# A change to a kernel

A Trainium2 kernel in raw Bass for eight cores. Each change is traced through the code before it is run; then its result is given, and at the end why.

## The inputs

From the reference program:

~~~python
D_MODEL = 1024
BATCH = 4
SEQ = 8192
DEPTH = 1
HEAD_DIM = 64
ATTN_HEADS = 8
KV_HEADS = 2
Q_PER_KV = ATTN_HEADS // KV_HEADS
WINDOW = 128
BLOCK = 128
ATTN_WIDTH = ATTN_HEADS * HEAD_DIM
KV_WIDTH = KV_HEADS * HEAD_DIM
POOL_WINDOWS = (2, 4, 8, 16)
POOL_GROUPS = len(POOL_WINDOWS)
POOL_WIDTH = D_MODEL - ATTN_WIDTH
POOL_GROUP_DIM = POOL_WIDTH // POOL_GROUPS
MIX_WIDTH = ATTN_WIDTH + POOL_WIDTH
IN_WIDTH = ATTN_WIDTH + 2 * KV_WIDTH + POOL_WIDTH
D_FF = ((8 * D_MODEL // 3 + 127) // 128) * 128
N_MOD = 9
ALPHA = (2.0 * DEPTH) ** 0.25
BETA = (8.0 * DEPTH) ** -0.25
LN_EPS = 1e-5
NEG_INF = -1e30
kernel_name = "hybrid_swa_sink_pool_macaron_deepnorm_adaln"
def setup_inputs(seed: int = 0) -> dict:
    key = jax.random.key(seed)
    ks = jax.random.split(key, 24)
    L, D, F = DEPTH, D_MODEL, D_FF
    nrm = lambda k, shape, s: jax.random.normal(k, shape, jnp.float32) * s
    col_scale = jnp.concatenate([
        jnp.ones((ATTN_WIDTH + KV_WIDTH,), jnp.float32),
        jnp.full((KV_WIDTH + POOL_WIDTH,), BETA, jnp.float32)])
    return {
        "x": nrm(ks[0], (BATCH, SEQ, D), 1.0),
        "c": nrm(ks[1], (BATCH, D), 1.0),
        "w_ada": nrm(ks[2], (L, D, N_MOD * D), 0.5 * D ** -0.5),
        "b_ada": nrm(ks[3], (L, N_MOD * D), 0.02),
        "ffn1_w_gate": nrm(ks[4], (L, D, F), D ** -0.5),
        "ffn1_w_up": nrm(ks[5], (L, D, F), BETA * D ** -0.5),
        "ffn1_w_down": nrm(ks[6], (L, F, D), BETA * F ** -0.5),
        "ln1_g": 1.0 + nrm(ks[7], (L, D), 0.02),
        "ln1_b": nrm(ks[8], (L, D), 0.02),
        "w_in": nrm(ks[9], (L, D, IN_WIDTH), D ** -0.5) * col_scale,
        "attn_sinks": nrm(ks[10], (L, ATTN_HEADS), 0.5),
        "pool_w_mix": nrm(ks[11], (L, POOL_GROUPS, POOL_GROUP_DIM, POOL_GROUP_DIM), POOL_GROUP_DIM ** -0.5),
        "pool_scale": 1.0 + nrm(ks[12], (L, POOL_WIDTH), 0.1),
        "w_out": nrm(ks[13], (L, MIX_WIDTH, D), BETA * MIX_WIDTH ** -0.5),
        "ln2_g": 1.0 + nrm(ks[14], (L, D), 0.02),
        "ln2_b": nrm(ks[15], (L, D), 0.02),
        "ffn2_w_gate": nrm(ks[16], (L, D, F), D ** -0.5),
        "ffn2_w_up": nrm(ks[17], (L, D, F), BETA * D ** -0.5),
        "ffn2_w_down": nrm(ks[18], (L, F, D), BETA * F ** -0.5),
        "ln3_g": 1.0 + nrm(ks[19], (L, D), 0.02),
        "ln3_b": nrm(ks[20], (L, D), 0.02),
    }
~~~

## The kernel

This version passes the check below. Parts that the changes do not touch are left out, as marked.

~~~python
import numpy as np
import ml_dtypes
from contextlib import ExitStack
import concourse.bass as bass
import concourse.mybir as mybir
from concourse.bass_utils import run_bass_kernel_spmd
F32 = mybir.dt.float32
BF16 = mybir.dt.bfloat16
U16 = mybir.dt.uint16
ALU = mybir.AluOpType
AF = mybir.ActivationFunctionType
AX = mybir.AxisListType
D = 1024
FF = 2816
NFC = 22
NGRP = 11
SEQ = 8192
TOK_OWN = 4096
NB_ALL = 33
TOK_IN = TOK_OWN + 128
ALPHA = 2.0 ** 0.25
LN_EPS = 1e-5
EPS_POST = LN_EPS / (ALPHA * ALPHA)
NEG = -1e30
POOL_WINDOWS = (2, 4, 8, 16)
ENG = ("pe", "act", "dve", "pool", "sp")
class Buf:
    def __init__(self, name, lo=None, hi=None):
        self.name = name
        self.lo, self.hi = lo, hi
        self.last_w = None
        self.readers = {}
        self.over = ()
        self.one = False
class Op:
    __slots__ = ("eng", "fn", "reads", "writes", "dur", "dma", "nbytes", "waits", "lag", "soft")
    def __init__(self, eng, fn, reads=(), writes=(), dur=0.1, dma=None, nbytes=0, waits=(), lag=0.0):
        self.lag = lag
        self.soft = 0.0
        self.eng, self.fn, self.dur, self.dma, self.nbytes, self.waits = eng, fn, dur, dma, nbytes, waits
        self.reads, self.writes = reads, writes
class Prog:
    def __init__(self, nc, es):
        self.nc, self.es = nc, es
        self.sems = {e: es.enter_context(nc.semaphore("s_" + e)) for e in ENG}
        self.cnt = {e: 0 for e in ENG}
        self.dcnt = {}
        self.q = {e: [] for e in ENG}
        self.waited = {e: {} for e in ENG}
        self.fin = {}
        self.free_at = {e: 0.0 for e in ENG}
        self.dma_at = {e: 0.0 for e in ENG}
        self.sw = []
        self.bufs = []
    def new_sem(self, name):
        self.sems[name] = self.es.enter_context(self.nc.semaphore(name))
        self.dcnt[name] = 0
        return name
    def buf(self, name, lo=None, hi=None):
        b = Buf(name, lo, hi)
        if lo is not None:
            b.over = [o for o in self.bufs if o.lo < hi and lo < o.hi]
            for o in b.over:
                o.over = list(o.over) + [b]
            self.bufs.append(b)
        return b
    def needs(self, op):
        need = {}
        def add(ev):
            if ev is not None and need.get(ev[0], 0) < ev[1]:
                need[ev[0]] = ev[1]
        for b in op.reads:
            add(b.last_w)
            if b.one:
                for kv in b.readers.items():
                    add(kv)
        for b in op.writes:
            add(b.last_w)
            for kv in b.readers.items():
                add(kv)
            for o in b.over:
                add(o.last_w)
                for kv in o.readers.items():
                    add(kv)
        for ev in op.waits:
            add(ev)
        return need
    def start(self, op):
        t = max(self.free_at[op.eng], op.soft)
        for ev in self.needs(op).items():
            if ev[0] == op.eng:
                continue
            f = self.fin[ev] + 0.1
            if op.lag and ev[0] not in ENG:
                f += op.lag
            if f > t:
                t = f
        return t
    def emit(self, op):
        t = self.start(op)
        eng = op.eng
        for b in op.reads:
            assert b.last_w is not None, b.name
        wl = []
        for k, v in self.needs(op).items():
            if k == eng and eng == "pe":
                continue
            if self.waited[eng].get(k, 0) >= v:
# ... lines 109 to 111 left out
        if op.dma is not None:
            self.dcnt[op.dma] += 16
            ev = (op.dma, self.dcnt[op.dma])
            if eng == "pool":
                if len(self.sw) >= 16:
                    t = max(t, self.sw[-16])
                self.free_at[eng] = t + 0.9
            else:
                self.free_at[eng] = t + 0.4
            t0 = max(self.dma_at[eng], t)
            busy = any(self.dma_at[o] > t0 for o in ENG if o != eng)
            self.dma_at[eng] = t0 + op.nbytes / (150e3 if busy else 285e3)
            self.fin[ev] = self.dma_at[eng] + 2.5
            if eng == "pool":
                self.sw.append(self.fin[ev])
        else:
            self.cnt[eng] += 1
            ev = (eng, self.cnt[eng])
            self.free_at[eng] = t + op.dur
            self.fin[ev] = t + op.dur + (0.2 if eng == "pe" else 0.05)
        self.q[eng].append((wl, op.fn, ev))
        for b in op.reads:
            if b.readers.get(ev[0], 0) < ev[1]:
                b.readers[ev[0]] = ev[1]
        for b in op.writes:
            b.last_w = ev
            b.readers = {}
        return ev
    def flush(self, block):
        qs, sems = self.q, self.sems
        def mk(eng):
            def body(e):
                for wl, fn, ev in qs[eng]:
                    for k, v in wl:
                        e.wait_ge(sems[k], v)
                    ins = fn(e)
                    ins.then_inc(sems[ev[0]], 1 if ev[0] in ENG else 16)
            return body
        block.tensor(mk("pe"))
        block.scalar(mk("act"))
        block.vector(mk("dve"))
        block.gpsimd(mk("pool"))
        block.sync(mk("sp"))
class Ring:
    gives = 0
    def __init__(self, items):
        self.free = list(items)
    def take(self):
        return self.free.pop(0) if self.free else None
    def give(self, x):
        self.free.append(x)
        Ring.gives += 1
class Sched:
    def __init__(self, P):
        self.P = P
        self.live = []
        self.flags = set()
        self.last = None
    def spawn(self, gen, prio):
        self.live.append([gen, None, prio])
        Ring.gives += 1
    def run(self):
        P = self.P
        while self.live:
            moved = True
            while moved:
                moved = False
                before = (len(self.flags), Ring.gives)
                for s in list(self.live):
                    if s[1] is None:
# ... lines 182 to 185 left out
                        except StopIteration:
                            self.live.remove(s)
                            moved = True
                moved = moved or before != (len(self.flags), Ring.gives)
            best = None
            for s in self.live:
                if s[1] is None or any(b.last_w is None for b in s[1].reads):
                    continue
                k = (round(P.start(s[1]), 2), s[2])
# ... lines 195 to 207 left out
def build_program():
    nc = bass.Bass("TRN2", target_bir_lowering=False)
    def din(name, shape, dt=F32):
        return nc.dram_tensor(name, list(shape), dt, kind="ExternalInput").ap()
# ... lines 212 to 229 left out
    out_c = nc.dram_tensor("out_c", [TOK_OWN, D], F32, kind="ExternalOutput").ap()
    scr_gu = nc.dram_tensor("scr_gu", [NGRP, 128, 8, 2, 256], BF16).ap()
    scr_d = nc.dram_tensor("scr_d", [2, 3, 128, 8, 512], BF16).ap()
    scr_win = nc.dram_tensor("scr_win", [128, 8, 1280], BF16).ap()
    scr_woa = nc.dram_tensor("scr_woa", [128, 4, D], BF16).ap()
    scr_wmo = nc.dram_tensor("scr_wmo", [128, 4, D], BF16).ap()
    scr_x1 = nc.dram_tensor("scr_x1", [TOK_IN, D], F32).ap()
    with ExitStack() as es:
        P = Prog(nc, es)
        S = Sched(P)
        flags = S.flags
        arena = es.enter_context(nc.sbuf_tensor("t_arena", [128, 207872 // 2], BF16))
        def view(lo, shape, dt=BF16):
            n = 1
            for s in shape:
                n *= s
            nb = n * (4 if dt == F32 else 2)
            ap = arena[:, lo // 2:(lo + nb) // 2]
            if dt != BF16:
                ap = ap.bitcast(dt)
            if len(shape) == 2:
                ap = ap.rearrange("p (a b) -> p a b", b=shape[1])
            elif len(shape) == 3:
                ap = ap.rearrange("p (a b c) -> p a b c", b=shape[1], c=shape[2])
            return ap
        class Tile:
            def __init__(self, name, lo, shape, dt=BF16):
                n = 1
                for s in shape:
                    n *= s
                self.ap = view(lo, shape, dt)
                self.buf = P.buf(name, lo, lo + n * (4 if dt == F32 else 2))
                self.name = name
                self.sem_name = None
                self.ring = None
            def sem(self):
                if self.sem_name is None:
                    self.sem_name = P.new_sem("d_" + self.name)
                return self.sem_name
        def sb(name, shape, dt=F32):
            return es.enter_context(nc.sbuf_tensor("t_" + name, list(shape), dt))
        G, W, A0, A1 = 0, 90112, 135168, 152064
        H0, H1, X0, N0, L0 = 168960, 175104, 181248, 193536, 199680
        ident = sb("ident_bf", [128, 128], BF16)
        masks = sb("masks", [128, 3, 128], BF16)
        negf = sb("negf", [128, 128])
        negsink = sb("negsink", [128, 8])
        sinkt = sb("sinkt", [128, 8])
        msc = sb("msc", [128, 6, 8])
        biasp = sb("biasp", [128, 72])
        pscale = sb("pscale", [128, 4])
        ct = sb("ct", [128, 8])
        csb = sb("csb", [128, 8], BF16)
        mhalf = sb("mhalf", [128, 4])
        NST = 8
        stt = sb("stt", [128, NST, 16])
        sgt = sb("sg", [128, 2, 384], BF16)
        att_s = sb("att_s", [128, 2, 4, 8])
        print("sbuf bytes remaining/partition:", nc.sbuf_bytes_remaining)
        B_const, B_cs, B_mh = P.buf("const"), P.buf("cs"), P.buf("mhalf")
        B_msc = [P.buf(f"msc{i}") for i in range(6)]
        B_sink = P.buf("sink")
        s_const, s_ct, B_ct = P.new_sem("d_const"), P.new_sem("d_ct"), P.buf("ct")
        ps = [es.enter_context(nc.psum_tensor(f"ps{i}", [128, 512], F32)) for i in range(8)]
        class Bank:
            def __init__(self, i):
                self.f = ps[i]
                self.h = ps[i][:].bitcast(BF16)
                self.buf = P.buf(f"ps{i}")
                self.buf.one = True
        banks = [Bank(i) for i in range(8)]
        FB = Ring(banks[0:4])
        XB = Ring(banks[4:8])
        def take(ring):
            while True:
                x = ring.take()
                if x is not None:
                    return x
                yield None
        def until(*keys):
            while not all(k in flags for k in keys):
                yield None
        st_ring = Ring([(stt[:, i, :], P.buf(f"st{i}")) for i in range(NST)])
        sg_ring = Ring([(sgt[:, i, :], P.buf(f"sg{i}")) for i in range(2)])
        xs1 = [Tile(f"xt{i}", X0 + i * 4096, [1024], F32) for i in range(3)]
        XR = Ring(xs1)
        NR = Ring([Tile(f"n2b{i}", N0 + i * 2048, [1024]) for i in range(3)])
        def dmaq(eng, out, in_, tile_sem, reads=(), writes=(), nbytes=0, waits=()):
            return Op(eng, lambda e: e.dma_start(out=out, in_=in_), reads, writes, 0.1, tile_sem, nbytes, waits)
        def mm_n(n):
            return max(n / 2400.0, 0.065)
        class HT:
            def __init__(self, name, lo):
                self.ap = view(lo, [8, 384])
                self.bufs = [P.buf(f"{name}_{k}", lo + k * 768, lo + (k + 1) * 768) for k in range(8)]
        class AT:
            def __init__(self, name, lo):
                self.ap = view(lo, [NFC, 384])
                self.bufs = [P.buf(f"{name}_{k}", lo + k * 768, lo + (k + 1) * 768) for k in range(NFC)]
        hTs = [HT("hT0", H0), HT("hT1", H1)]
        aTs = [AT("aT0", A0), AT("aT1", A1)]
        def ln_stats(src, B_src, eps):
            st, B_st = yield from take(st_ring)
            for h in range(2):
                yield Op("dve", lambda e, h=h: e.bn_stats(out=st[:, h * 6:h * 6 + 6], in_=src[:, h * 512:(h + 1) * 512]),
                         [B_src], [B_st], 0.69)
            yield Op("dve", lambda e: e.bn_aggr(out=st[:, 12:14], in_=st[:, 0:12]), [B_st], [B_st], 0.21)
            yield Op("dve", lambda e: e.tensor_scalar_add(out=st[:, 14:15], in0=st[:, 13:14], scalar1=eps), [B_st], [B_st], 0.15)
            yield Op("pool", lambda e: e.tensor_tensor(out=st[:, 14:15], in0=st[:, 14:15], in1=mhalf[:, 0:1], op=ALU.pow),
                     [B_st, B_mh], [B_st], 1.0)
            yield Op("dve", lambda e: e.tensor_scalar(out=st[:, 15:16], in0=st[:, 12:13], scalar1=st[:, 14:15], scalar2=-1.0,
                                                      op0=ALU.mult, op1=ALU.mult), [B_st], [B_st], 0.21)
            return st, B_st
        def act_affine(out, src, st, reads, writes, dur=1.24):
            return Op("act", lambda e: e.activation(out=out, in_=src, func=AF.Identity, scale=st[:, 14:15], bias=st[:, 15:16]),
                      reads, writes, dur)
        def mod_block(load, n2, key, keep=None):
            if keep is None:
                x = yield from take(XR)
                yield load(x)
            else:
                x = keep
            st, B_st = yield from ln_stats(x.ap, x.buf, LN_EPS)
            while not n2:
                yield None
            yield act_affine(n2[0].ap, x.ap, st, [x.buf, B_st], [n2[0].buf])
            st_ring.give((st, B_st))
            if keep is None:
                XR.give(x)
            flags.add(key)
        def hT_evac(bk, kcs, T, hT, mi, key, j, r):
            kc = kcs
            out, src = hT.ap[:, kc, 0:T], bk.h[:, j * 384:j * 384 + T]
            sc, bi = msc[:, 2 * mi + 1, kc:kc + 1], msc[:, 2 * mi, kc:kc + 1]
            rd = [bk.buf, B_msc[2 * mi], B_msc[2 * mi + 1]]
            if r % 2 == 0:
                yield Op("act", lambda e: e.activation(out=out, in_=src, func=AF.Identity, scale=sc, bias=bi), rd, [hT.bufs[kc]], 0.68)
            else:
                yield Op("dve", lambda e: e.tensor_scalar(out=out, in0=src, scalar1=sc, scalar2=bi, op0=ALU.mult, op1=ALU.add),
                         rd, [hT.bufs[kc]], 0.55)
            flags.add(key)
        def free_when(ring, item, *keys):
            yield from until(*keys)
            ring.give(item)
        def transposes(n2s, hT, mi, tag, prio):
            T = len(n2s) * 128
            for r in range(4):
                bk = yield from take(XB)
                def tr(e, r=r, bk=bk):
                    for j in range(2):
                        for b, n2 in enumerate(n2s):
                            ins = e.transpose(out=bk.h[:, j * 384 + b * 128:j * 384 + (b + 1) * 128],
                                              in_=n2.ap[:, (2 * r + j) * 128:(2 * r + j + 1) * 128], identity=ident[:])
                    return ins
                yield Op("pe", tr, [n2.buf for n2 in n2s] + [B_const], [bk.buf], 0.07 * 2 * len(n2s))
                for j in range(2):
                    S.spawn(hT_evac(bk, 2 * r + j, T, hT, mi, (tag, "ev", 2 * r + j), j, r), 0)
                S.spawn(free_when(XB, bk, (tag, "ev", 2 * r), (tag, "ev", 2 * r + 1)), 0)
            for n2 in n2s:
                NR.give(n2)
            yield from until(*[(tag, "ev", k) for k in range(8)])
            flags.add(tag + ("hT",))
        def load_block(dram, gb, rd=()):
            def mk(x):
                return dmaq("sp", x.ap, dram[gb * 128:(gb + 1) * 128, :], x.sem(), rd, [x.buf], 524288)
            return mk
        def take_n2(k, box):
            while len(NR.free) < k:
                yield None
            n2s = [NR.take() for _ in range(k)]
            for b, n2 in zip(box, n2s):
                b.append(n2)
            Ring.gives += 1
            return n2s
        def pre_ffn1(t, hT, gate=()):
            yield from until("mh", *gate)
            box = [[] for _ in range(3)]
            for i in range(3):
                S.spawn(mod_block(load_block(x_c, 3 * t + i), box[i], ("n1", t, i)), 2)
            n2s = yield from take_n2(3, box)
            yield from until(*[("n1", t, i) for i in range(3)])
            yield from transposes(n2s, hT, 0, ("t1", t), 2)
        wgu = [Tile(f"wgu{j}", G + j * 8192, [8, 2, 256]) for j in range(NGRP)]
        wd1 = [Tile(f"wd{k}", W + k * 2048, [1024]) for k in range(NFC)]
        def silu_evac(fc, bg, bu, aT, T, key):
            sg, B_sg = yield from take(sg_ring)
            yield Op("act", lambda e: e.activation(out=sg[:, 0:T], in_=bg.f[:, 0:T], func=AF.Silu), [bg.buf], [B_sg], 0.19 + T / 1200)
            FB.give(bg)
            yield Op("dve", lambda e: e.tensor_tensor(out=aT.ap[:, fc, 0:T], in0=bu.f[:, 0:T], in1=sg[:, 0:T], op=ALU.mult),
                     [bu.buf, B_sg], [aT.bufs[fc]], (T + 130) / 960)
            FB.give(bu)
            sg_ring.give((sg, B_sg))
            flags.add(key)
        def ffn_mm(bk, w, gu, s2, hT, T):
            def mm(e):
                for kc in range(8):
                    ins = e.matmul(bk.f[:, 0:T], lhsT=w.ap[:, kc, gu, s2 * 128:(s2 + 1) * 128], rhs=hT.ap[:, kc, 0:T],
                                   start=(kc == 0), stop=(kc == 7))
                return ins
            return Op("pe", mm, [w.buf] + hT.bufs, [bk.buf], 8 * mm_n(T))
        def gateup1(pairs, tag):
            for fc in range(NFC):
                w = wgu[fc // 2]
                for q, (hT, aT) in enumerate(pairs):
                    bg = yield from take(FB)
                    yield ffn_mm(bg, w, 0, fc % 2, hT, 384)
                    bu = yield from take(FB)
                    yield ffn_mm(bu, w, 1, fc % 2, hT, 384)
                    S.spawn(silu_evac(fc, bg, bu, aT, 384, (tag, "aT", q, fc)), 0)
                if fc % 2 == 1:
                    flags.add((tag, "slot", fc // 2))
            flags.add((tag, "gu"))
        def ln_tail(x, lnt, eps, key, store=None):
            st, B_st = yield from ln_stats(x.ap, x.buf, eps)
            yield act_affine(x.ap, x.ap, st, [x.buf, B_st], [x.buf])
            st_ring.give((st, B_st))
            yield Op("dve", lambda e: e.tensor_tensor(out=x.ap, in0=x.ap, in1=lnt[0].ap, op=ALU.mult), [x.buf, lnt[0].buf], [x.buf], 1.23)
            yield Op("pool", lambda e: e.tensor_tensor(out=x.ap, in0=x.ap, in1=lnt[1].ap, op=ALU.add), [x.buf, lnt[1].buf], [x.buf], 2.35)
            if store is not None:
                yield store(x)
                if key[0] == "out":
                    out_events.append(S.last)
                (x.ring or XR).give(x)
            flags.add(key)
        ln1 = [Tile("ln1g", L0, [1024], F32), Tile("ln1b", L0 + 4096, [1024], F32)]
        ln3 = [Tile("ln3g", L0, [1024], F32), Tile("ln3b", L0 + 4096, [1024], F32)]
        ln2 = [Tile("ln2g", G + 65536, [1024], F32), Tile("ln2b", G + 69632, [1024], F32)]
        XH = Ring([Tile("xh1", H1, [1024], F32)])
        for x in XH.free:
            x.ring = XH
        B_x1 = [P.buf(f"x1_{g}") for g in range(NB_ALL)]
        out_events = []
        def load_ln(lnt, i, gate=()):
            yield from until(*gate)
            for k, src in enumerate((lng_d[i], lnb_d[i])):
                yield dmaq("sp", lnt[k].ap, src.partition_broadcast(128), lnt[k].sem(), (), [lnt[k].buf], 524288)
        def add_evac(bk, x, h, key, ring=None):
            yield Op("dve", lambda e: e.tensor_tensor(out=x.ap[:, h * 512:(h + 1) * 512], in0=bk.f[:], in1=x.ap[:, h * 512:(h + 1) * 512],
                                                      op=ALU.add), [bk.buf, x.buf], [x.buf], 0.69)
            (ring or FB).give(bk)
            flags.add(key)
        def res_load(load, box, ring=None):
            x = yield from take(ring or XR)
            yield load(x)
            box.append(x)
        def after(gen, *keys):
            yield from until(*keys)
            yield from gen
        def down_first(aT):
            boxes = [[] for _ in range(3)]
            bks = []
            for i in range(6):
                ring = FB if i < 4 else XB
                bks.append(((yield from take(ring)), ring))
            for fc in range(NFC):
                if fc == NFC // 2:
                    for b in range(3):
                        S.spawn(res_load(load_block(x_c, b), boxes[b]), 2)
                def mm(e, fc=fc):
                    for b in range(3):
                        for h in range(2):
                            ins = e.matmul(bks[2 * b + h][0].f[:], lhsT=aT.ap[:, fc, b * 128:(b + 1) * 128],
                                           rhs=wd1[fc].ap[:, h * 512:(h + 1) * 512], start=(fc == 0), stop=(fc == NFC - 1))
                    return ins
                yield Op("pe", mm, [aT.bufs[fc], wd1[fc].buf], [b[0].buf for b in bks], 6 * mm_n(512))
            for b in range(3):
                while not boxes[b]:
# ... lines 497 to 499 left out
                def store(x, gb=b):
                    return dmaq("sp", scr_x1[gb * 128:(gb + 1) * 128, :], x.ap, x.sem(), [x.buf], [B_x1[gb]], 524288)
                S.spawn(after(ln_tail(boxes[b][0], ln1, EPS_POST, ("x1", b), store), ("ev1", 0, b, 0), ("ev1", 0, b, 1)), 1)
            flags.add(("S0", "down", 0))
        def down1(t, aT, tag):
            for b in range(3):
                gb = 3 * t + b
                box = []
                S.spawn(res_load(load_block(x_c, gb), box, XH if tag == "S9" and b == 1 else XR), 2)
                for h in range(2):
                    bk = yield from take(FB)
                    for part in range(2):
                        def mm(e, part=part, h=h, bk=bk, b=b):
                            for fc in range(part * 11, part * 11 + 11):
                                ins = e.matmul(bk.f[:], lhsT=aT.ap[:, fc, b * 128:(b + 1) * 128], rhs=wd1[fc].ap[:, h * 512:(h + 1) * 512],
                                               start=(fc == 0), stop=(fc == NFC - 1))
                            return ins
                        fcs = range(part * 11, part * 11 + 11)
                        yield Op("pe", mm, [aT.bufs[f] for f in fcs] + [wd1[f].buf for f in fcs], [bk.buf], 11 * mm_n(512))
                    while not box:
                        yield None
                    S.spawn(add_evac(bk, box[0], h, ("ev1", t, b, h)), 0)
                def store(x, gb=gb):
                    return dmaq("sp", scr_x1[gb * 128:(gb + 1) * 128, :], x.ap, x.sem(), [x.buf], [B_x1[gb]], 524288)
                S.spawn(after(ln_tail(box[0], ln1, EPS_POST, ("x1", gb), store), ("ev1", t, b, 0), ("ev1", t, b, 1)), 1)
            flags.add((tag, "down", t))
        def load_small():
            yield Op("dve", lambda e: e.memset(mhalf[:], -0.5), [], [B_mh], 0.1)
            flags.add("mh")
            yield dmaq("act", ct[:], c_c, s_ct, (), [B_ct], 4096)
            lst = [(biasp[:], b_ada), (ident[:], ident_d), (masks[:], masks_d), (negf[:], negf_d), (sinkt[:], sinks_d),
                   (pscale[:], pscale_d)]
            for i, (dst, src) in enumerate(lst):
                yield dmaq("act", dst, src, s_const, (), [], 4096)
            B_const.last_w = (s_const, P.dcnt[s_const])
            flags.add("small")
            yield Op("dve", lambda e: e.tensor_scalar_mul(out=negsink[:], in0=sinkt[:], scalar1=-1.0), [B_const], [B_sink], 0.1)
        def cs_gen():
            yield from until("small")
            yield Op("act", lambda e: e.activation(out=csb[:], in_=ct[:], func=AF.Silu), [B_ct], [B_cs], 1.5)
            flags.add("cs")
        ada0 = [Tile(f"ada0_{k}", A0 + k * 4096, [2, 1024]) for k in range(8)]
        def ada_first():
            bk = yield from take(FB)
            for i in range(8):
                t = ada0[i]
                yield dmaq("pool", t.ap, w_ada[i // 4][2 * (i % 4):2 * (i % 4) + 2].rearrange("k p n -> p k n"), t.sem(), (), [t.buf], 1048576)
            flags.add("ada0_loads")
            yield from until("cs")
            for i in range(8):
                def mm(e, i=i):
                    for k in range(2):
                        kc = 2 * (i % 4) + k
                        for d in range(8):
                            c = (i // 4) * 8 + d
                            ins = e.matmul(bk.f[:, c:c + 1], lhsT=ada0[i].ap[:, k, d * 128:(d + 1) * 128], rhs=csb[:, kc:kc + 1],
                                           start=(i == 0 and k == 0 and d == 0), stop=(i == 7 and k == 1 and d == 7), skip_group_check=True)
                    return ins
                yield Op("pe", mm, [ada0[i].buf, B_cs], [bk.buf], 16 * 0.04)
            for k in range(2):
                yield ada_out(bk, 8 * k, k, k)
            FB.give(bk)
            flags.add("ada0")
        def ada_out(bk, col, sec, slot):
            if slot % 2 == 0:
                return Op("dve", lambda e: e.tensor_tensor(out=msc[:, slot, :], in0=bk.f[:, col:col + 8], in1=biasp[:, sec * 8:sec * 8 + 8],
                                                           op=ALU.add), [bk.buf, B_const], [B_msc[slot]], 0.15)
            return Op("dve", lambda e: e.scalar_tensor_tensor(out=msc[:, slot, :], in0=bk.f[:, col:col + 8], scalar=1.0,
                                                              in1=biasp[:, sec * 8:sec * 8 + 8], op0=ALU.add, op1=ALU.add),
                      [bk.buf, B_const], [B_msc[slot]], 0.15)
        def ada_section(sec, stages, slot=None, gate=None, gate_tile=None, lag=15.0, loaded=False):
            bks = []
            for h in range(1 if gate is None else 2):
                bks.append((yield from take(XB)))
            bk = bks[0]
            n = len(stages)
            def ld(kc):
                t = stages[kc % n]
                return dmaq("pool", t.ap, w_ada[sec][kc], t.sem(), (), [t.buf], 524288)
            for kc in range(0 if loaded else min(n, 8)):
                yield ld(kc)
            for kc in range(8):
                t = stages[kc % n]
                def mm(e, kc=kc, t=t):
                    if gate is not None:
                        for h in range(2):
                            ins = e.matmul(bks[h].f[:], lhsT=csb[:, kc:kc + 1].to_broadcast([128, 128]), rhs=t.ap[:, h * 512:(h + 1) * 512],
                                           start=(kc == 0), stop=(kc == 7))
                        return ins
                    for d in range(8):
                        ins = e.matmul(bk.f[:, d:d + 1], lhsT=t.ap[:, d * 128:(d + 1) * 128], rhs=csb[:, kc:kc + 1],
                                       start=(kc == 0 and d == 0), stop=(kc == 7 and d == 7), skip_group_check=True)
                    return ins
                yield Op("pe", mm, [t.buf, B_cs], [b.buf for b in bks], 8 * 0.04 if gate is None else 0.43, lag=lag)
                if kc + n < 8:
                    yield ld(kc + n)
            if gate is None:
                yield ada_out(bk, 0, sec, slot)
                XB.give(bk)
                flags.add(("msc", slot))
            else:
                yield dmaq("sp", gate_tile.ap, b_ada_r[sec:sec + 1, :].partition_broadcast(128), gate_tile.sem(), (), [gate_tile.buf], 524288)
                for h in range(2):
                    hs = slice(h * 512, (h + 1) * 512)
                    yield Op("dve", lambda e, h=h, hs=hs: e.tensor_tensor(out=gate_tile.ap[:, hs], in0=bks[h].f[:], in1=gate_tile.ap[:, hs], op=ALU.add),
                             [bks[h].buf, gate_tile.buf], [gate_tile.buf], 0.69)
                    XB.give(bks[h])
                flags.add(("gate", gate))
        def fold_op(out, src, gt, scale, rd, wr, lag=10.0):
            return Op("dve", lambda e: e.scalar_tensor_tensor(out=out, in0=src, scalar=scale, in1=gt.ap, op0=ALU.mult, op1=ALU.mult),
                      rd, wr, 1.25, lag=lag)
        g1stage = [Tile(f"g1s{k}", W + 22528 + k * 2048, [1024]) for k in range(8)]
        gate1 = Tile("gate1", L0, [1024], F32)
        wst = [Tile(f"wst{i}", W + 24576 + i * 4096, [1024], F32) for i in range(5)] + [Tile("wst5", L0 + 4096, [1024], F32)]
        WST = (0, 1, 2, 3, 4, 0, 1, 2, 3, 4, 0, 1, 2, 1, 3, 2, 4, 3, 5, 4, -1, 5)
        def gu_load(j):
            return dmaq("pool", wgu[j].ap.rearrange("p k g n -> p k (g n)"), wgu_d[0][j].rearrange("k p n -> p k n"), wgu[j].sem(), (), [wgu[j].buf], 2097152)
        def load_gu1():
            yield from until("ada0_loads")
            for j in range(NGRP):
                if j == 7:
                    flags.add("gu1_some")
                    yield from until("g1loads")
                yield gu_load(j)
        def fold_wd1():
            yield from until("gu1_some", "cs")
            for kc in range(8):
                t = g1stage[kc]
                yield dmaq("pool", t.ap, w_ada[2][kc], t.sem(), (), [t.buf], 524288)
            flags.add("g1loads")
            yield from ada_section(2, g1stage, gate=0, gate_tile=gate1, lag=3.0, loaded=True)
            xs = None
            for k in range(NFC):
                x = wst[WST[k]] if WST[k] >= 0 else (yield from take(XR))
                if WST[k] < 0:
                    xs = x
# ... lines 636 to 641 left out
        def fold_one1(k, x):
            yield dmaq("sp", x.ap, wdn[0][k * 128:(k + 1) * 128, :], x.sem(), (), [x.buf], 524288)
            if k > 0:
                yield from until(("wd1", k - 1))
            yield fold_op(wd1[k].ap, x.ap, gate1, 0.5 / ALPHA, [x.buf, gate1.buf], [wd1[k].buf], 0.0)
            flags.add(("wd1", k))
# ... lines 648 to 658 left out
        def wmix_prep():
            yield dmaq("pool", wmixb.ap, wmix_d.rearrange("g c d -> c g d"), wmixb.sem(), (), [wmixb.buf], 262144)
            bk = yield from take(XB)
            def tr(e):
                for g in range(4):
                    ins = e.transpose(out=bk.h[:, g * 128:(g + 1) * 128], in_=wmixb.ap[:, g, :], identity=ident[:])
                return ins
            yield Op("pe", tr, [wmixb.buf, B_const], [bk.buf], 0.3)
            yield Op("act", lambda e: e.activation(out=wmixT.ap.rearrange("p g n -> p (g n)"), in_=bk.h[:, 0:512], func=AF.Copy),
                     [bk.buf], [wmixT.buf], 0.6)
            XB.give(bk)
        def fold_wout():
            for c in range(4):
                yield dmaq("sp", fst.ap, w_out[c], fst.sem(), (), [fst.buf], 524288)
                yield fold_op(fout.ap, fst.ap, gateb, 1.0 / ALPHA, [fst.buf, gateb.buf], [fout.buf])
                yield dmaq("sp", scr_woa[:, c, :], fout.ap, fout.sem(), [fout.buf], [], 262144)
                B_woa.last_w = S.last
            for g in range(4):
                yield dmaq("sp", fst.ap, w_out[4 + g], fst.sem(), (), [fst.buf], 524288)
                yield Op("dve", lambda e, g=g: e.tensor_scalar(out=fst.ap, in0=fst.ap, scalar1=pscale[:, g:g + 1], scalar2=1.0 / ALPHA,
                                                               op0=ALU.mult, op1=ALU.mult), [fst.buf, B_const], [fst.buf], 0.7, lag=10.0)
                yield fold_op(fout.ap, fst.ap, gateb, 1.0, [fst.buf, gateb.buf], [fout.buf])
                for h in range(2):
                    bk = yield from take(XB)
                    yield Op("pe", lambda e, g=g, h=h, bk=bk: e.matmul(bk.f[:], lhsT=wmixT.ap[:, g, :], rhs=fout.ap[:, h * 512:(h + 1) * 512],
                                                                       start=True, stop=True), [wmixT.buf, fout.buf], [bk.buf], 0.3, lag=4.0)
                    yield Op("act", lambda e, h=h, bk=bk: e.activation(out=wmoo.ap[:, h * 512:(h + 1) * 512], in_=bk.f[:], func=AF.Copy),
                             [bk.buf], [wmoo.buf], 0.6)
                    XB.give(bk)
                yield dmaq("sp", scr_wmo[:, g, :], wmoo.ap, wmoo.sem(), [wmoo.buf], [], 262144)
                B_wmo.last_w = S.last
            flags.add("wout")
        def bg_work():
# ... lines 692 to 704 left out
        def fold_wd2(ln):
            fs, fo = ((fst, fout), (fst2, fout2))[ln]
            for k in range(ln, NFC, 2):
                yield dmaq("sp", fs.ap, wdn[1][k * 128:(k + 1) * 128, :], fs.sem(), (), [fs.buf], 524288)
                yield fold_op(fo.ap, fs.ap, gateb, 0.25 / ALPHA, [fs.buf, gateb.buf], [fo.buf], 6.0)
                yield dmaq("sp", scr_d[:, k // 8, :, k % 8, :].rearrange("h p n -> p h n"), fo.ap.rearrange("p (h n) -> p h n", n=512),
                           fo.sem(), [fo.buf], [], 262144)
                d2_evs[ln] = S.last
            flags.add(f"wd2_{ln}")
        d2_evs = {}
        lanes = [(P.buf(f"lane{i}"), P.new_sem(f"d_lane{i}")) for i in range(2)]
        def casts():
            yield from until(("S0", "down", 1))
# ... lines 718 to 723 left out
            t0 = max(P.free_at.values())
            for i, (dst, src, nb, j) in enumerate(jobs):
                op = dmaq("pool", dst, src, lanes[i % 2][1], (), [], nb)
                op.soft = t0
                t0 += nb / 90e3
# ... lines 729 to 732 left out
        def p1_main():
            yield from until(("t1", 0, "hT"))
            yield from gateup1_gated([(hTs[0], aTs[0]), (hTs[1], aTs[1])], "S0", 0)
            S.spawn(pre_ffn1(2, hTs[0]), 2)
# ... lines 737 to 739 left out
            for t in range(2, 9):
                yield from until(("t1", t, "hT"))
                yield from gateup1([(hTs[0], aTs[0])], ("T", t))
                if t < 8:
                    S.spawn(pre_ffn1(t + 1, hTs[0]), 2)
                else:
                    S.spawn(pre_ffn1(9, hTs[0]), 2)
                    S.spawn(pre_ffn1(10, hTs[1], ("bg", ("t1", 9, "hT"))), 2)
                yield from until((("T", t), "aT", 0, 21))
                yield from down1(t, aTs[0], ("T", t))
            yield from until(("t1", 9, "hT"), ("t1", 10, "hT"), "bg")
            yield from gateup1([(hTs[0], aTs[0]), (hTs[1], aTs[1])], "S9")
            yield from until(("S9", "aT", 0, 21), ("S9", "aT", 1, 21))
# ... lines 753 to 755 left out
        def gateup1_gated(pairs, tag, _):
            for fc in range(NFC):
                w = wgu[fc // 2]
                for q, (hT, aT) in enumerate(pairs):
                    yield from until(("t1", q, "hT"))
                    bg = yield from take(FB)
                    yield ffn_mm(bg, w, 0, fc % 2, hT, 384)
                    bu = yield from take(FB)
                    yield ffn_mm(bu, w, 1, fc % 2, hT, 384)
                    S.spawn(silu_evac(fc, bg, bu, aT, 384, (tag, "aT", q, fc)), 0)
            flags.add((tag, "gu"))
# ... lines 767 to 799 left out
        m_tiles = [[3 * i + 1, 3 * i + 2, 3 * i + 3] for i in range(10)] + [[31, 32]]
        NT2 = len(m_tiles)
        WR = Ring(ring2[0:1])
        wq = []
        def p2_setup():
            yield from until(("S9", "slot", 2), "bg", "casts")
            evw = cast_evs[None]
            yield dmaq("sp", win.ap, scr_win, win.sem(), (), [win.buf], 2621440, tuple(evw))
            flags.add("mixw")
            yield from until(("S9", "slot", 9))
            for x in xs2[:2]:
                XR.give(x)
            yield from until(("proj", 0))
            yield dmaq("sp", woa.ap, scr_woa, woa.sem(), [B_woa], [woa.buf], 1048576)
            yield dmaq("sp", wmo.ap, scr_wmo, wmo.sem(), [B_wmo], [wmo.buf], 1048576)
            yield dmaq("sp", amat.ap, amat_d, amat.sem(), (), [amat.buf], 524288)
            flags.add("outw")
        def p2_mem():
            yield from until("p1")
            for w in ring2[1:]:
                WR.give(w)
            for x in xs2[2:]:
                XR.give(x)
            flags.add("p2mem")
        def stream2():
            yield from until(("S9", "gu"), "casts", "bg")
            for t in range(NT2):
                for j in range(NGRP):
                    w = yield from take(WR)
                    yield dmaq("sp", w.ap, scr_gu[j].rearrange("p a b c -> p (a b c)"), w.sem(), (), [w.buf], 1048576,
                               tuple(cast_evs[j]))
                    flags.add(("w2", t, j))
                    wq.append(w)
                for h in range(2):
                    for s in range(3):
                        n = 8 if s < 2 else 6
                        w = yield from take(WR)
                        yield dmaq("sp", w.ap[:, 0:n * 512], scr_d[h, s][:, 0:n, :].rearrange("p a b -> p (a b)"), w.sem(),
                                   [], [w.buf], n * 131072, tuple(d2_evs.values()))
                        wq.append(w)
        def next_w():
            while not wq:
                yield None
            return wq.pop(0)
        def m_pre(t, blocks, gate):
            yield from until(*gate)
            box = [[] for _ in blocks]
            for i, gb in enumerate(blocks):
                S.spawn(after(mod_block(load_block(scr_x1, gb, [B_x1[gb]]), box[i], ("n2", t, i)), ("x1", gb)), 2)
            n2s = yield from take_n2(len(blocks), box)
            yield from until(*[("n2", t, i) for i in range(len(blocks))])
            yield from until(("S9", "slot", 3))
            yield from transposes(n2s, hTm0 if t <= 0 else hTm1, 1, ("t2", t), 2)
        def x_evac(eng, bk, out, src, wr, key, dur):
            if eng == "act":
                yield Op("act", lambda e: e.activation(out=out, in_=src, func=AF.Copy), [bk.buf], wr, dur)
            else:
                yield Op("dve", lambda e: e.tensor_copy(out=out, in_=src), [bk.buf], wr, dur)
            XB.give(bk)
            flags.add(key)
        def m_proj(t, blocks, par, with_q):
            T = len(blocks) * 128
            hTm = hTm0 if t <= 0 else hTm1
            yield from until(("t2", t, "hT"), "mixw", ("S9", "slot", 5))
            if with_q:
                if t > 0:
                    yield from until(*[("qk", gb) for gb in m_tiles[t - 1]])
                for c in range(4):
                    bk = yield from take(XB)
                    def mm(e, c=c, bk=bk):
                        for kc in range(8):
                            ins = e.matmul(bk.f[:, 0:T], lhsT=win.ap[:, kc, c * 128:(c + 1) * 128], rhs=hTm.ap[:, kc, 0:T],
                                           start=(kc == 0), stop=(kc == 7))
                        return ins
                    yield Op("pe", mm, [win.buf] + hTm.bufs, [bk.buf], 8 * mm_n(T))
                    S.spawn(x_evac("act", bk, qT.ap[:, c, 0:T], bk.f[:, 0:T], [qT.buf], ("q", t, c), 0.5), 0)
            bk = yield from take(XB)
            def mmk(e):
                for kc in range(8):
                    ins = e.matmul(bk.f[:, 0:T], lhsT=win.ap[:, kc, 512:640], rhs=hTm.ap[:, kc, 0:T], start=(kc == 0), stop=(kc == 7))
                return ins
            yield Op("pe", mmk, [win.buf] + hTm.bufs, [bk.buf], 8 * mm_n(T))
            def k_evac(bk=bk):
                if with_q:
                    yield Op("act", lambda e: e.activation(out=kT[par].ap[:, 1:1 + len(blocks), :].rearrange("p a b -> p (a b)"), in_=bk.f[:, 0:T],
                                                           func=AF.Copy), [bk.buf], [kT[par].buf], 0.5)
                yield Op("dve", lambda e: e.tensor_copy(out=kT[1 - par].ap[:, 0, :], in_=bk.f[:, T - 128:T]), [bk.buf], [kTp[1 - par]], 0.3)
                XB.give(bk)
                flags.add(("k", t))
# ... lines 889 to 894 left out
                def mmv(e, b=b, b1=b1, b2=b2):
                    for kc in range(8):
                        for i, bb in enumerate((b1, b2)):
                            ins = e.matmul(bb.f[:, 0:320], lhsT=hTm.ap[:, kc, b * 128:(b + 1) * 128],
                                           rhs=win.ap[:, kc, 640 + i * 320:960 + i * 320], start=(kc == 0), stop=(kc == 7))
                    return ins
# ... lines 901 to 907 left out
        def att_block(t, b, gb, par):
# ... lines 909 to 911 left out
            E = yield from take(Et)
# ... lines 913 to 918 left out
                def mm(e, half=half, bks=bks):
                    for ci in range(2):
                        for kv in range(2):
                            ins = e.matmul(bks[kv].f[:, ci * 256:(ci + 1) * 256], lhsT=qT.ap[kv * 64:(kv + 1) * 64, 2 * half + ci, b * 128:(b + 1) * 128],
                                           rhs=kT[par].ap[kv * 64:(kv + 1) * 64, b:b + 2, :].rearrange("p a n -> p (a n)"), start=True, stop=True)
                    return ins
# ... lines 925 to 944 left out
                def ex(e, half=half, bks=bks):
                    for kv in range(2):
                        for ci in range(2):
                            h = kv * 4 + 2 * half + ci
                            ins = e.activation(out=E.ap[:, h, :], in_=bks[kv].f[:, ci * 256:ci * 256 + 128], func=AF.Exp, scale=0.125,
                                               bias=nm[:, h:h + 1], accum_out=Z[:, h:h + 1])
                    return ins
# ... lines 952 to 963 left out
            bk = yield from take(XB)
            def tr(e, bk=bk):
                for h in range(8):
                    ins = e.transpose(out=bk.h[:, h * 128:(h + 1) * 128], in_=Pn.ap[:, h, :], identity=ident[:])
                return ins
# ... lines 969 to 978 left out
            def pv(e, bk=bk):
                for i, (pt, vv) in enumerate(((PTc, vc), (PTp, vp))):
                    for kv in range(2):
                        ins = e.matmul(bk.f[kv * 64:(kv + 1) * 64, :], lhsT=vv.ap[:, kv * 64:(kv + 1) * 64],
                                       rhs=pt.ap[:, kv * 4:(kv + 1) * 4, :].rearrange("p h n -> p (h n)"), start=(i == 0), stop=(i == 1))
                return ins
# ... lines 985 to 991 left out
            def pl(e, bk=bk):
                for g in range(4):
                    e.matmul(bk.f[:, g * 128:(g + 1) * 128], lhsT=vp.ap[:, 128 + g * 128:256 + g * 128], rhs=amat.ap[:, a0 + g, :], start=True, stop=False)
                    ins = e.matmul(bk.f[:, g * 128:(g + 1) * 128], lhsT=vc.ap[:, 128 + g * 128:256 + g * 128], rhs=amat.ap[:, a0 + 4 + g, :],
                                   start=False, stop=True)
                return ins
# ... lines 998 to 1006 left out
                def mo(e, h=h, bk=bk):
                    for c in range(4):
                        e.matmul(bk.f[:], lhsT=at.ap[:, c, :], rhs=woa.ap[:, c, h * 512:(h + 1) * 512], start=(c == 0), stop=False)
                    for g in range(4):
                        ins = e.matmul(bk.f[:], lhsT=po.ap[:, g, :], rhs=wmo.ap[:, g, h * 512:(h + 1) * 512], start=False, stop=(g == 3))
                    return ins
                yield Op("pe", mo, [at.buf, po.buf, woa.buf, wmo.buf], [bk.buf], 8 * mm_n(512))
                def oe(h=h, bk=bk):
                    yield Op("dve", lambda e: e.tensor_tensor(out=x.ap[:, h * 512:(h + 1) * 512], in0=bk.f[:], in1=x.ap[:, h * 512:(h + 1) * 512],
                                                              op=ALU.add), [bk.buf, x.buf], [x.buf], 0.69)
                    XB.give(bk)
                    flags.add(("oe", gb, h))
# ... lines 1019 to 1024 left out
        def ln2_gen():
            yield from load_ln(ln2, 1, (("S9", "slot", 8),))
            flags.add("ln2")
        def ln3_gen():
            yield from until(*[("x1", gb) for gb in range(NB_ALL)])
            yield from load_ln(ln3, 2)
            flags.add("ln3")
        def c_pre(t, gate):
            yield from until(*gate)
            blocks = m_tiles[t]
            yield from until(*[("x2", gb) for gb in blocks])
            box = [[] for _ in blocks]
            for i, gb in enumerate(blocks):
                S.spawn(mod_block(None, box[i], ("n3", t, i), keep=x2[gb]), 1)
            n2s = yield from take_n2(len(blocks), box)
            yield from until(*[("n3", t, i) for i in range(len(blocks))])
            yield from transposes(n2s, hTc, 2, ("t3", t), 1)
        def tanh_evac(fc, bg, bu, T, key):
            th = yield from take(th_ring)
            yield Op("act", lambda e: e.activation(out=th.ap[:, 0:T], in_=bg.f[:, 0:T], func=AF.Tanh, scale=0.5), [bg.buf], [th.buf], 0.19 + T / 1200)
# ... lines 1045 to 1054 left out
        def c_main():
            yield from until("p2mem")
            S.spawn(c_pre(0, ()), 1)
            for t in range(NT2):
                blocks = m_tiles[t]
                nb = len(blocks)
                T = nb * 128
# ... lines 1062 to 1070 left out
                            def mm(e, bk=bk, gu=gu, s2=s2, wv=wv, T=T):
                                for kc in range(8):
                                    ins = e.matmul(bk.f[:, 0:T], lhsT=wv[:, kc, gu, s2 * 128:(s2 + 1) * 128], rhs=hTc.ap[:, kc, 0:T],
                                                   start=(kc == 0), stop=(kc == 7))
                                return ins
# ... lines 1076 to 1091 left out
                            def mm(e, s=s, n=n, bk=bk, b=b, wv=wvs[s]):
                                for i in range(n):
                                    fc = s * 8 + i
                                    ins = e.matmul(bk.f[:], lhsT=aT2.ap[:, fc, b * 128:(b + 1) * 128], rhs=wv[:, i, :], start=(fc == 0),
                                                   stop=(fc == NFC - 1))
                                return ins
# ... lines 1098 to 1102 left out
                            def store(x, gb=gb):
                                return dmaq("sp", out_c[(gb - 1) * 128:gb * 128, :], x.ap, x.sem(), [x.buf], [], 524288)
                            S.spawn(after(ln_tail(x2[gb], ln3, EPS_POST, ("out", gb), store), ("ev3", gb, 0), ("ev3", gb, 1)), 1)
        def m_main():
            yield from until("casts", ("msc", 2), ("msc", 3), ("t1", 10, "hT"))
            S.spawn(m_pre(-1, [0], ()), 2)
            yield from m_proj(-1, [0], 1, False)
            for t in range(NT2):
                S.spawn(m_pre(t, m_tiles[t], () if t == 0 else ([("x1", gb) for gb in range(27, NB_ALL)] if t == 1 else (("C", t - 2, 21),))), 2)
                yield from m_proj(t, m_tiles[t], t % 2, True)
                for b, gb in enumerate(m_tiles[t]):
                    S.spawn(att_block(t, b, gb, t % 2), 1)
# ... lines 1115 to 1127 left out
_NC_CACHE = {}
def _consts():
    ident = np.eye(128, dtype=np.float32)
# ... lines 1131 to 1150 left out
def gu_layout(g, u):
    v = np.stack([g.reshape(8, 128, NGRP, 256), u.reshape(8, 128, NGRP, 256)], axis=3)
    return np.ascontiguousarray(v.transpose(2, 0, 1, 3, 4)).reshape(NGRP, 8, 128, 512)
# ... lines 1154 to 1162 left out
    ident, masks, neg, a_gen, a_first = _consts()
    bf = ml_dtypes.bfloat16
# ... lines 1165 to 1206 left out
~~~

## The check

Each version is built for the chip and then run in the instruction-level simulator with its race detector on. The run must end, and the outputs must be finite and agree with the reference within bounds. A version can fail by a data race, a semaphore race, a deadlock, NaN or inf, wrong values, a read of memory that it has not written, or a refusal by the build. The simulator fills memory that was never written with NaN and refuses most reads of bytes that still belong to an earlier tile. The race detector takes semaphore waits and drains, with what follows from them, as order. Queue order serves between TensorE's matmuls and transposes, except in the row-tile case below; on another engine it does not order a compute instruction's write after an earlier compute instruction's read, whatever the distance. It also counts as data races, when nothing orders them, two engines on one PSUM bank and 32-partition quadrant, reads included; two matmuls from different row tiles of one tiling mode into one bank and quadrant; and two Pool instructions in which different Q7 cores both read or both write the same 16 partitions, the cores being counted from each operand's start partition. A wait on an engine's compute instruction covers its earlier compute instructions. Most reads of SBUF or PSUM bytes last written under another tensor's name are refused, padding included.

## Change 1, to the kernel above

~~~diff
--- before.py
+++ after.py
@@ -322,6 +322,7 @@
             def __init__(self, name, lo):
                 self.ap = view(lo, [8, 384])
                 self.bufs = [P.buf(f"{name}_{k}", lo + k * 768, lo + (k + 1) * 768) for k in range(8)]
+                self.sem = P.new_sem("d_" + name)
         class AT:
             def __init__(self, name, lo):
                 self.ap = view(lo, [NFC, 384])
@@ -357,37 +358,22 @@
             if keep is None:
                 XR.give(x)
             flags.add(key)
-        def hT_evac(bk, kcs, T, hT, mi, key, j, r):
-            kc = kcs
-            out, src = hT.ap[:, kc, 0:T], bk.h[:, j * 384:j * 384 + T]
+        def modulate(T, hT, mi, kc):
+            v = hT.ap[:, kc, 0:T]
             sc, bi = msc[:, 2 * mi + 1, kc:kc + 1], msc[:, 2 * mi, kc:kc + 1]
-            rd = [bk.buf, B_msc[2 * mi], B_msc[2 * mi + 1]]
-            if r % 2 == 0:
-                yield Op("act", lambda e: e.activation(out=out, in_=src, func=AF.Identity, scale=sc, bias=bi), rd, [hT.bufs[kc]], 0.68)
-            else:
-                yield Op("dve", lambda e: e.tensor_scalar(out=out, in0=src, scalar1=sc, scalar2=bi, op0=ALU.mult, op1=ALU.add),
-                         rd, [hT.bufs[kc]], 0.55)
-            flags.add(key)
-        def free_when(ring, item, *keys):
-            yield from until(*keys)
-            ring.give(item)
+            return Op("dve", lambda e: e.tensor_scalar(out=v, in0=v, scalar1=sc, scalar2=bi, op0=ALU.mult, op1=ALU.add),
+                      [hT.bufs[kc], B_msc[2 * mi], B_msc[2 * mi + 1]], [hT.bufs[kc]], 0.25)
         def transposes(n2s, hT, mi, tag, prio):
             T = len(n2s) * 128
-            for r in range(4):
-                bk = yield from take(XB)
-                def tr(e, r=r, bk=bk):
-                    for j in range(2):
-                        for b, n2 in enumerate(n2s):
-                            ins = e.transpose(out=bk.h[:, j * 384 + b * 128:j * 384 + (b + 1) * 128],
-                                              in_=n2.ap[:, (2 * r + j) * 128:(2 * r + j + 1) * 128], identity=ident[:])
-                    return ins
-                yield Op("pe", tr, [n2.buf for n2 in n2s] + [B_const], [bk.buf], 0.07 * 2 * len(n2s))
-                for j in range(2):
-                    S.spawn(hT_evac(bk, 2 * r + j, T, hT, mi, (tag, "ev", 2 * r + j), j, r), 0)
-                S.spawn(free_when(XB, bk, (tag, "ev", 2 * r), (tag, "ev", 2 * r + 1)), 0)
-            for n2 in n2s:
+            for i, n2 in enumerate(n2s):
+                op = Op("sp", lambda e, i=i, n2=n2: e.dma_start_transpose(out=hT.ap[:, :, i * 128:(i + 1) * 128], in_=n2.ap),
+                        [n2.buf], hT.bufs if i == 0 else [], 0.1, hT.sem, 262144)
+                yield op
                 NR.give(n2)
-            yield from until(*[(tag, "ev", k) for k in range(8)])
+            for bf in hT.bufs:
+                bf.last_w = (hT.sem, P.dcnt[hT.sem])
+            for kc in range(8):
+                yield modulate(T, hT, mi, kc)
             flags.add(tag + ("hT",))
         def load_block(dram, gb, rd=()):
             def mk(x):
~~~

### Trace

1. The diff, hunk by hunk.
- Hunk 1: each `HT` gains one DMA semaphore, `d_hT0`, `d_hT1` and one for the later `HT` `hTm0`, whose construction is left out.
- Hunk 2a: `hT_evac` and `free_when` go. `modulate` is new: an in-place DVE `tensor_scalar` on `hT.ap[:, kc, 0:T]` with scalars from `msc`.
- Hunk 2b: the PE transposes through `XB` banks go. For each block i, SP issues `dma_start_transpose` from `n2.ap` ([128, 1024] bf16) into `hT.ap[:, :, i*128:(i+1)*128]` ([128, 8, 128]) on `hT.sem`. Only i = 0 declares `hT.bufs` as written. `NR.give(n2)` follows each DMA, `last_w` is set by hand after the loop, and eight `modulate` ops follow.

2. Is the transpose legal? The Trainium skill, "DMA: Bandwidth & Descriptors", requires an HWDGE queue, an SBUF destination, a 2-byte dtype, a partition count that is a multiple of 16 and 32-byte alignment.
- The queue is SP, the dtype bf16, the partitions 128.
- H0 = 168960 = 32·5280, H1 = 175104 = 32·5472 and N0 = 193536 = 32·6048. The chunk step is 768 B and the block step 256 B, both multiples of 32.
- Every transpose issues from SP, so there is a single transposing stream.
- The destination is 3-D and the source 2-D. The Trainium skill does not say how the builder pairs such shapes. The needed mapping is `hT[p, kc, tok] = n2[tok, kc*128+p]`; this stays an open risk of refusal or wrong values, and the verdict is not placed on it.

3. Do the modulates wait for all data? For tile t = 0: DMA 0, 1 and 2 raise `d_hT0` to 16, 32 and 48. `bf.last_w = (hT.sem, 48)`, so `modulate` for kc = 0 waits for 48, the full count of everything issued so far, which only all three completions reach. The `ffn_mm` ops read `hT.bufs`, whose `last_w` is then the DVE event of each modulate. That path is closed by the hand-set `last_w`. The operand is legal too: exact in-place overlap, one SBUF tensor input, two fp32 pointer scalars, all starting at partition 0.

4. Write-after-read on `hT`. DMA 0 lists `hT.bufs` as writes, so `needs` adds their `last_w`, their readers (the PE matmuls of the previous tile) and those of overlapping buffers. These become `e.wait_ge` on SP before DMA 0. DMAs 1 and 2 declare no writes, but they issue after those waits on the same sequencer and write disjoint columns, 128–255 and 256–383. The overlap of `xh1` with H1: a later load into it sees the modulates' DVE events through `over`, and those follow the wait for the full count. No hazard on `hT` itself.

5. The reader events on `n2`. In `emit`, a DMA gets `ev = (op.dma, self.dcnt[op.dma])`, and `b.readers[ev[0]] = ev[1]` is stored on each read buffer. `NR` holds three tiles and `take_n2(3, box)` takes them in order. After tile 0:
- n2b0 readers: (`d_hT0`, 16)
- n2b1 readers: (`d_hT0`, 32)
- n2b2 readers: (`d_hT0`, 48)

The correction after the loop touches only `hT.bufs`; nothing raises the `n2` entries to 48.

6. Who waits on those values? The next `mod_block` yields `act_affine(n2[0].ap, x.ap, st, [x.buf, B_st], [n2[0].buf])`, a write, so `needs` adds every reader of that buffer. The ring gives back n2b0, n2b1, n2b2 in order, and the next `take_n2(3)` hands n2b0 to block 0. The ACT queue therefore gets a wait `d_hT0 >= 16` for block 0, `>= 32` for block 1 and `>= 48` for block 2. The filter `if self.waited[eng].get(k, 0) >= v` drops a wait only when ACT already waited for as much on that same key. ACT no longer writes `hT` (the evacuation left with `hT_evac`), so it has no earlier wait on `d_hT0`. The rest of that filter is left out. Blocks could be emitted out of order in one tile, but all three `mod_block`s are spawned in order 0, 1, 2, load in that order and have equal cost, and the pattern recurs on every tile: a middle reuse of `hT0` with base count 48·m yields waits at 48·m+16 and 48·m+32.

7. Can different increments meet `d_hT0 >= 16`? Look at SP between DMA 0 and DMA 1. `needs` for DMA 1 holds only `n2b1.last_w`, an ACT event; it has no writes and no `waits`. Nothing makes SP wait for DMA 0's completion before DMA 1 or DMA 2 issue, and other SP DMAs wait on their own tiles' semaphores or on engines. Flags `("n1", t, i)` hold before `transposes` starts, so the three issue nearly back to back. The same skill page states that each participating engine adds its own +1, that completion is not FIFO per issuing engine, and that with two DMAs in flight on one semaphore a wait for the first multiple of 16 can be filled by the later DMA's early completions. So 16 can be met by parts of DMAs 0, 1 and 2 while DMA 0 still reads n2b0.

8. Is the wait covered by another order? For tile 1 (into `hT1`), `act_affine` also waits for its `B_st`, written last by DVE. If that DVE op came after tile 0's modulates in DVE order, the wait for 48 would be inherited. But `modulate` reads `B_msc[0]` and `B_msc[1]`, and the scheduler skips an op while `any(b.last_w is None for b in s[1].reads)`. Those buffers are written only at the end of `ada_first`, after eight 1 MiB weight loads and their matmuls. The statistics of tile 1 need only an `XR` slot and a load, so they can be emitted well before tile 0's modulates; the spawn point of `pre_ffn1(1, …)` is left out. On that schedule the ACT wait at 16 is the only guard, and it is ambiguous. In the passing version the reader entry was a PE event, `[n2.buf for n2 in n2s]` on the op `tr`, which counted in order; that wait went with the removed block.

9. Remaining places. Removing the `XB` takes only relaxes that ring. `B_const` is no longer needed here, since `ident` is unused on this path. The last tile, `m_tiles[10] = [31, 32]`, has T = 256: two DMAs, count +32, modulate on columns 0–255, all written. The tile `m_pre(-1, [0])` has one DMA and an exact count. With two blocks, the first `n2` still carries a partial value. Three extra semaphores are small against the 256 on the core, of which some are reserved, though the total cannot be formed from the printed lines. SBUF use does not grow.

10. Weighing. The build may refuse or mis-map the 2-D to 3-D transpose, which the printed lines cannot decide. The fault they do show is the ACT wait on `hT.sem` at 16 and 32 of a group of three unordered DMAs, reached at the first reuse of an `n2` tile and on later tiles. The same spot is also an unordered overwrite of n2b0 against DMA 0's read, so a data race report is the second candidate; the wait executes before the write, so the semaphore race is expected first.

Verdict before the run: it fails with a semaphore race (chance of passing: 20 in 100).

### Result

The version failed with a semaphore race.

~~~text
SemaphoreRace: Activation (I-15127) waits for semaphore $107 d_hT0 >= 16, which can be met by SP (I-25317) (incremented it to 16) and also by SP (I-25324) (incremented it to 48): on hardware the wait may pass after either.
~~~

## Trying a fix

Steps 5 to 7 hold. Activation's `d_hT0 >= 16` is an `n2` reader entry; the SP DMAs that raise the count to 16 and 48 belong to one unordered group. Every `n2` reader entry must carry the group's full count before its tile returns to `NR`.

~~~diff
--- before.py
+++ after.py
@@ -370,7 +370,9 @@
                         [n2.buf], hT.bufs if i == 0 else [], 0.1, hT.sem, 262144)
                 yield op
-                NR.give(n2)
             for bf in hT.bufs:
                 bf.last_w = (hT.sem, P.dcnt[hT.sem])
+            for n2 in n2s:
+                n2.buf.readers[hT.sem] = P.dcnt[hT.sem]
+                NR.give(n2)
             for kc in range(8):
                 yield modulate(T, hT, mi, kc)
~~~

The next write of any `n2` tile now waits for all transposes of its group, 48 for the first. Later increments on the same semaphore follow the modulates, which waited for that count, so they cannot race. Holding the tiles until the loop ends adds no circular wait, since `take_n2` takes a whole group. No semaphore or space is added. The unseen risk is the 2-D to 3-D mapping of the transpose, which may give wrong values. Chance of passing: 77 in 100.

The patched version passed the check.

The run confirms that waiting for the group's full count removes the race and that the transpose builds with values within bounds; the patched version was not run on a chip. The patch cures the fault and keeps the change. It gives up the early return of single tiles to `NR`, and an Activation write into the first `n2` can no longer overlap the group's later transposes. Raising `readers` and moving `NR.give(n2)` were tested only together. The printed code shows no other place to mend.

## Why change 1 failed

The rule comes from the Trainium skill, "DMA: Bandwidth & Descriptors": when several in-flight DMAs share a semaphore, a partial count can be filled by a later DMA's early completions, so by itself it does not prove that a given one has finished. On a chip, ACT could overwrite `n2` while the first transpose still reads it.

The original kernel also reused `n2` through `NR.give(n2)`, but its reader was the PE op `tr`, an engine event counted in order.

The trace in hindsight. Steps 5 to 7 decided it.

Step 6, "recurs on every tile", is false: `m_pre(-1, [0])` issues one DMA with an exact count. Step 8, "need only an `XR` slot and a load", omits a `st_ring` slot and `B_mh`. Step 7's clause that other SP DMAs wait only on their own tiles' semaphores or on engines is also false: the `woa` load waits through `B_woa` for `fout`'s store, and a load from `scr_x1` waits through `B_x1` on the storing tile's semaphore. The try's "Steps 5 to 7 hold" is too broad by the clauses named in steps 6 and 7. None of them changes the outcome.

Step 8 rested on the left-out spawn of tile 1, step 6 on a guessed block order, step 9's three semaphores partly on a left-out constructor.

Step 2's doubt is settled for build and simulator only: the transpose built, and the patched version keeps its operands. Step 10's second candidate, the overwrite of the first `n2`, is the same defect; the patched version lacks it.

To carry over. When a change puts several in-flight DMAs on one semaphore, list every wait value derived from it, including those recorded on the source buffers for reuse, and check that each equals the full count of the group, or that another order already covers that wait.
